# A change to a kernel

A Trainium2 kernel in raw Bass. Each change is traced through the code before it is run; then its result is given, and at the end why.

## The inputs

From the reference program:

~~~python
D_MODEL = 1024
BATCH = 1
SEQ = 256
DEPTH = 2
GROUP_WIDTH = D_MODEL // 2
D_MIX = 3 * GROUP_WIDTH
ATTN_HEADS = 4
ATTN_HEAD_DIM = GROUP_WIDTH // (2 * ATTN_HEADS)
Q_BLOCK = 128
SSD_HEAD_DIM = 64
SSD_HEADS = GROUP_WIDTH // SSD_HEAD_DIM
SSD_GROUPS = 2
SSD_STATE = 128
SSD_CONV = 4
SSD_CHUNK = 128
SSD_XBC = GROUP_WIDTH + 2 * SSD_GROUPS * SSD_STATE
SC_WIDTH = GROUP_WIDTH
SC_CONV = 3
D_FF = 2816
N_EXPERTS = 8
TOP_K = 2
D_FF_EXPERT = 3584
MOE_BLOCK = 256
EPS = 1e-6
QK_WIDTH = ATTN_HEADS * 2 * ATTN_HEAD_DIM
IN_WIDTHS = (QK_WIDTH, QK_WIDTH, ATTN_HEADS * 2 * ATTN_HEAD_DIM,
             GROUP_WIDTH, SSD_XBC, SSD_HEADS,
             SC_WIDTH, SC_WIDTH, SC_WIDTH)
IN_COLS = sum(IN_WIDTHS)
IN_SPLITS = tuple(int(v) for v in np.cumsum(IN_WIDTHS)[:-1])
kernel_name = 'hymba_style_diffattn_ssd_shortconv_moe'
~~~

The reference program's inputs, by name, type and shape:

~~~text
x: float32 [1, 256, 1024]
c: float32 [1, 1024]
w_mod: float32 [2, 1024, 6144]
b_mod: float32 [2, 6144]
norm_mix_pre: float32 [2, 1024]
norm_mix_post: float32 [2, 1024]
norm_ffn_pre: float32 [2, 1024]
norm_ffn_post: float32 [2, 1024]
w_in: float32 [2, 1024, 4616]
w_out: float32 [2, 1536, 1024]
lambda_qk: float32 [2, 4, 64]
attn_subln: float32 [2, 128]
ssd_conv_w: float32 [2, 4, 1024]
ssd_conv_b: float32 [2, 1024]
ssd_dt_bias: float32 [2, 8]
ssd_a_log: float32 [2, 8]
ssd_d: float32 [2, 8]
ssd_norm: float32 [2, 512]
sconv_w: float32 [2, 3, 512]
ffn_w1: float32 [1, 1024, 2816]
ffn_w3: float32 [1, 1024, 2816]
ffn_w2: float32 [1, 2816, 1024]
moe_router: float32 [1, 1024, 8]
moe_w1: float32 [1, 8, 1024, 3584]
moe_w3: float32 [1, 8, 1024, 3584]
moe_w2: float32 [1, 8, 3584, 1024]
~~~

## The kernel

This version passes the check below. Parts that the changes do not touch are left out, as marked.

~~~python
import math
from contextlib import ExitStack
import concourse.bass as bass
from concourse import mybir
ALU = mybir.AluOpType
ACT = mybir.ActivationFunctionType
AX = mybir.AxisListType
F32 = mybir.dt.float32
F32R = mybir.dt.float32r
I32 = mybir.dt.int32
U32 = mybir.dt.uint32
P = 128
EPS = 1e-6
NEG = -1e30
D = 1024
SEQ = 256
DEPTH = 2
GW = D // 2
HEADS = 4
HD = GW // (2 * HEADS)
SH, SP_, SG, SN = 8, 64, 2, 128
XBC = GW + 2 * SG * SN
SCONV, CCONV = 3, 4
FF = 2816
NE = 8
FE = 3584
KT = D // P
TT = SEQ // P
NM = 6 * KT
OFF = dict(q=0, k=GW, v=2 * GW, z=3 * GW, xbc=4 * GW, dt=4 * GW + XBC)
# ... lines 31 to 33 left out
SLOT = 2048
RING = 6
STAGES = 3
JSTAGES = 6
LEAD = 3
FCH = 512
NCH = FE // FCH
JOB_SLOTS = NCH * 6
EXTRA = 4
COL_RANK = [NE - 1, 0, 0, 3, 4, 5, 6, 1, 2]
COL_BIG, COL_SMALL, COL_LOOP = 1, 3, 7
NCOL = len(COL_RANK) + EXTRA
SMALL = 64
NSMALL = 4
NOTHER = NE - 2 - NSMALL
LOOP_MIN, LOOP_MAX = 1 + NOTHER, 1 + NOTHER + EXTRA
G_SLOTS = (1 + NSMALL) * JOB_SLOTS
NQ = FF // 256
NMOD = NM // 2
FIRST_MOD = 2 * KT // 2
PE_MODS = (1, 3, 5)
OUTS = [("xbc", 0), ("xbc", 1), ("xbc", 2), ("xbc", 3), ("q", 0), ("k", 0), ("v", 0), ("v", 1),
        ("q", 1), ("k", 1), ("gc", 0), ("u", 0), ("gb", 0), ("gc", 1), ("u", 1), ("gb", 1),
        ("z", 0), ("z", 1)]
NOUT = len(OUTS)
TOKEN_MAJOR = ("v", "z")
WOUT_ORDER = [4, 5, 0, 1, 2, 3]
MIX_STEP = [1, 2, 3, 3, 4, 4]
NU = HEADS * TT
BESIDE = {
# ... lines 64 to 76 left out
BEHIND = {
# ... lines 78 to 93 left out
WITHIN = {0: [("ssdn", 0), ("tile", 8)], 1: [("tile", 9)], 2: [("ssdT", 0), ("tile", 10)], 3: [("tile", 11)]}
TILES = {"mix0": [(0, i) for i in range(8, 20)],
         "ffn": [(0, i) for i in range(20, 24)] + [(1, i) for i in range(15)],
         "mix1": [(1, i) for i in range(15, 24)]}
LATE = TILES["mix0"][8:]
SUM_AT = [6, 8, 9, 10, 11, 12, 13, 14, 16]
LATE_SUM_AT = [2, 3, 4, 4]
FINS = {(0, 0): (0, 8), (0, 1): (8, 16), (0, 2): (16, 20), (0, 3): (20, 24),
        (1, 0): (0, 15), (1, 1): (15, 24)}
def group():
    small = []
    for c in range(NSMALL * NCH):
        small += [("S", "w1", c, 0), ("S", "w1", c, 1), ("S", "w3", c, 0), ("S", "w3", c, 1)]
        if c:
            small += [("S", "w2", c - 1, 0), ("S", "w2", c - 1, 1)]
    small += [("S", "w2", NSMALL * NCH - 1, 0), ("S", "w2", NSMALL * NCH - 1, 1)]
    slots = []
    for ch in range(NCH):
        behind = [4, 2 if ch == 0 else 4, 3, 5, 4, 4] if ch < NCH - 1 else [6, 6, 6, 6, 2, 0]
        for (kind, half), n in zip([("w1", 0), ("w1", 1), ("w3", 0), ("w3", 1), ("w2", 0), ("w2", 1)], behind):
            slots.append(("B", kind, ch, half))
            slots += small[:n]
            del small[:n]
    assert not small and len(slots) == G_SLOTS
    return slots
GROUP = group()
AT = {slot: g for g, slot in enumerate(GROUP)}
LAST_C = NSMALL * NCH - 1
def steps_at(*steps):
    table = {}
    for g, step in steps:
        table.setdefault(min(g, G_SLOTS - 1), []).append(step)
    return table
def s_at(c):
    return max(AT["S", "w3", c, 1], AT["S", "w2", c - 1, 1] if c else 0)
def b_at(ch):
    return AT["B", "w3", ch, 1] + 2
def sum_at(j):
    return AT["S", "w2", NCH * j + NCH - 1, 1]
def lag(c):
    return 1 if c == LAST_C else 2
def half_order(ch):
    return (1, 0) if ch == NCH - 1 else (0, 1)
PLACES_C = 22
CS, BS = range(NSMALL * NCH), range(NCH)
GROUP_PE = steps_at(*[(s_at(c), ("sT", c)) for c in CS], *[(s_at(NCH * j - 1), ("rows", j)) for j in range(1, NSMALL)],
                    *[(b_at(ch), ("bT", ch)) for ch in BS], *[(sum_at(j) + 3, ("sum", j)) for j in range(NSMALL - 1)],
                    (sum_at(NSMALL - 1), ("next", 0)),
                    (G_SLOTS, ("sum", NSMALL - 1)))
GROUP_ACT = steps_at((2, ("y0", 0)),
                     *[(AT["S", "w3", c, 0] + 2, ("s1", c)) for c in CS], *[(AT["S", "w3", c, 1] + 2 + (c < LAST_C), ("s3", c)) for c in CS],
                     *[(s_at(c) + lag(c) + (c < LAST_C), ("silu", c)) for c in CS], *[(s_at(NCH * j - 1) + 3, ("rows", j)) for j in range(1, NSMALL)],
                     *[(s_at(c) + lag(c) + 1 + (c < LAST_C), ("hi", c)) for c in CS],
                     *[(AT["B", "w3", ch, 0] + 2, ("bsilu", ch)) for ch in BS], *[(b_at(ch) + 2, ("bhi", ch)) for ch in BS],
                     *[(sum_at(j) + 2, ("raw", j)) for j in range(NSMALL - 1)],
                     *[(sum_at(j) + 5, ("sum", j)) for j in range(NSMALL - 1)],
                     (G_SLOTS, ("next", 0)), (G_SLOTS, ("raw", NSMALL - 1)))
GROUP_DVE = steps_at(*[(s_at(c) + lag(c), ("act", c)) for c in CS], *[(s_at(NCH * j - 1) + 2, ("rows", j)) for j in range(1, NSMALL)],
                     *[(s_at(c) + lag(c) + 1, ("lo", c)) for c in CS],
                     *[(AT["B", "w3", ch, 1] + 2, ("bact", ch)) for ch in BS], *[(b_at(ch) + 2, ("blo", ch)) for ch in BS],
                     *[(AT["B", "w2", ch, 1] + 3, ("bsum", ch)) for ch in BS],
                     (14, ("gates", 0)), (50, ("back", 0)),
                     (s_at(PLACES_C - 2) + 2, ("select", 0)), (AT["S", "w3", PLACES_C + 1, 0], ("places", 0)),
                     (G_SLOTS, ("next", 0)))
def by_pe(l, i):
    return l == 0 and i in PE_MODS
def schedule():
    s = []
    staged = [DEPTH * (NOUT + len(WOUT_ORDER)) + 3 * NQ]
    def split(l=0):
        if staged[0]:
            staged[0] -= 1
            s.append(("split", l, 0))
    def mods(l, a, b):
        for i in range(a, b):
            if by_pe(l, i):
                continue
            s.append(("mod", l, i))
            if by_pe(l, i + 1):
                s.append(("pemod", l, i + 1))
            s.append(("modcol", l, i))
# ... lines 175 to 185 left out
        def steps(names):
            for name, j in names:
                s.append(("mod",) + tiles[j] if name == "tile" else (name, l, j))
# ... lines 189 to 245 left out
RMS = ["pre_mix", "ssd", "attn", "post_mix", "pre_ffn", "post_ffn"]
WIDE = ["pre_mix", "post_mix", "pre_ffn", "post_ffn"]
RMS_OF = dict(pre_mix=D, ssd=GW // SG, attn=2 * HD, post_mix=D, pre_ffn=D, post_ffn=D)
def lam_init(layer):
    return 0.8 - 0.6 * math.exp(-0.3 * layer)
def build(nc, x, c, w_mod, b_mod, norm_mix_pre, norm_mix_post, norm_ffn_pre, norm_ffn_post,
# ... lines 252 to 254 left out
    def k_rows(w, k0, nk, col, n):
        return w.rearrange("(t p) n -> p t n", p=P)[:, k0:k0 + nk, col:col + n]
    def out_slot(l, i):
        kind, half = OUTS[i]
        if kind in TOKEN_MAJOR:
            return k_rows(w_in[l], half * 4, 4, OFF[kind], 512)
        return k_rows(w_in[l], 0, KT, OFF[kind] + 256 * half, 256)
    SCHED = schedule()
# ... lines 263 to 268 left out
    ND = len(staged_src)
# ... lines 270 to 282 left out
    NS = len(stream)
# ... lines 284 to 287 left out
    JOB = []
# ... lines 289 to 294 left out
    def slot_of(kind, ch):
        return JOB.index((kind, ch, 1))
# ... lines 297 to 299 left out
    def job_source(e, kind, ch, half):
        if kind == "w2":
            return w2_v[bass.ds(e, 1), :, ch * 4 + half * 2:ch * 4 + half * 2 + 2, :].rearrange("e p t n -> (e p) t n")
        v = w1_v if kind == "w1" else w3_v
        return v[bass.ds(e, 1), :, half * 4:half * 4 + 4, ch * FCH:(ch + 1) * FCH].rearrange("e p t n -> (e p) t n")
    with ExitStack() as ctx:
        def sb(name, shape, dt=F32, stack=ctx):
            return stack.enter_context(nc.sbuf_tensor(name, shape, dt))
        def sem(name):
            return ctx.enter_context(nc.semaphore(name))
# ... lines 310 to 336 left out
        ident = sb("ident", [P, P])
# ... lines 338 to 367 left out
        PADX = CCONV - 1
        PADU = SCONV - 1
# ... lines 370 to 435 left out
        rows = m("rows", [P, TT, 2], I32)
# ... lines 437 to 441 left out
        fold = m("fold", [P, SMALL])
        sx = m("sx", [P, KT, 2 * SMALL], F32R)
        s_up, s_gate = gate_row[:, 0:FCH], gate_row[:, FCH:]
        s_silu, s_act = m_silu[:, 0:FCH // 2], m_silu[:, FCH // 2:]
# ... lines 446 to 451 left out
        h_rows = nc.dram_tensor("tokens", (SEQ, D), F32, kind="Internal").ap()
        y_rows = nc.dram_tensor("moe_rows", ((NCOL + 1) * P, D), F32, kind="Internal").ap()
        ps = ctx.enter_context(nc.psum_tensor("ps", [P, 8, 512], F32))
        def pair(b):
            return ps[:, b:b + 2, :].rearrange("p b n -> p (b n)")
        def mod_bank(l, i):
            if (l, i) in LATE:
                return 6
            return 3 if l and (l, i) in TILES["ffn"] else 2
        mod_order = [(l, i) for name, l, i in SCHED if name == "modcol"]
        assert mod_order == [(l, i) for name, l, i in SCHED if name == "mod"]
        FIN_AT = {fin: n + 1 for n, fin in enumerate((l, i) for name, l, i in SCHED if name == "modfin")}
        SSDB = 3
        DTC, ACC, ALC, CBC = 0, 16, 32, 256
        def norm_bank(l, s, g):
            return (0, 1, 4, 5)[g] if (l, s) == (1, 0) else 4 + g
        def grow_bank(l, i):
            return 4 if i == 0 else 6 if l else 0
        LGB, RB = 2, 3
        UPB, GATEB, TPB, YB = 0, 1, 2, 4
        XB, IDXB = [3, 6], 7
        SUP, SGATE = 6, 7
        def ahead(job):
            return 0 if isinstance(job, int) else job * JOB_SLOTS + G_SLOTS
        def ahead_landed(job):
            return 0 if isinstance(job, int) else job * (16 * JOB_SLOTS // RING) + 16 * G_SLOTS // RING
        PART = SLOT // 2
        def parts_of(i, job=0):
            here = 0 if isinstance(job, int) else job * (2 * JOB_SLOTS) + 2 * G_SLOTS
            return [here + (ND + 2 * i + part + 1) for part in range(2)]
        def columns(part):
            return slice(part * PART, (part + 1) * PART)
        GN, GD = NS + JOB_SLOTS, ND + JOB_SLOTS
        landed = [sem(f"weights_landed{i}") for i in range(RING)]
# ... lines 486 to 585 left out
        rows_cleared = sem("rows_cleared")
        rows_ready = sem("rows_ready")
        y_landed = [sem(f"y_landed{t}") for t in range(TT)]
        stored = sem("stored")
        gsel_ready = sem("gsel_ready")
        gx_done, gx_hi, gx_lo = sem("gx_done"), sem("gx_hi"), sem("gx_lo")
        s_out, s_tp, s_sl, s_ac, s_th, s_tl = (sem(n) for n in ("s_out", "s_tp", "s_sl", "s_ac", "s_th", "s_tl"))
        b_sl, b_ac, b_tp, b_th, b_tl, b_done, b_out = (sem(n) for n in (
            "b_sl", "b_ac", "b_tp", "b_th", "b_tl", "b_done", "b_out"))
        sraw_ready, ssum_done, ssum_out = sem("sraw_ready"), sem("ssum_done"), sem("ssum_out")
        g_kept = sem("g_kept")
        s_free = sem("s_free")
        block = ctx.enter_context(nc.Block())
        def through(name, l, i):
            return staged_at[name, l, i] + 1
        def rq(l, name):
            return l * len(RMS) + RMS.index(name)
        def block_of(l, name, t):
            return TT * (len(WIDE) * l + WIDE.index(name)) + t + 1
        def col(tile, row):
            return pcol[:, tile * P + row:tile * P + row + 1]
        def cols(tile, row, n):
            return pcol[:, tile * P + row:tile * P + row + n]
        ROW_BMOD = 8
        GAIN = {"pre_mix": 0, "post_mix": 16, "pre_ffn": 32, "post_ffn": 48}
        ROW_CW = 64
        ROW_CB, ROW_SW, ROW_SN, ROW_AS = 0, 16, 40, 48
        DT_BIAS, A_LOG, D_SKIP = range(3)
        NOUT_Z = OUTS.index(("z", 1)) + 1
        NOUT_V = OUTS.index(("v", 1)) + 1
        NOUT_GB = OUTS.index(("gb", 1)) + 1
        @block.sync
        def _(sp):
            sp.dma_start(c_raw[:], c.rearrange("b (t p) -> p (b t)", p=P), allow_slow_non_contiguous=True).then_inc(c_landed, 16)
            for n, (_, _, src) in enumerate(stream):
                if n == 2:
# ... lines 622 to 627 left out
            def load_expert(job, e):
                for i, (kind, ch, half) in enumerate(JOB):
                    s = (NS + i) % RING
                    sp.wait_ge(st_used, ahead(job) + (ND + i - RING + 1))
                    src = job_source(e, kind, ch, half)
                    sp.dma_start(ring[:, s, :].rearrange("p (a b) -> p a b", a=src.shape[1]),
                                 src).then_inc(landed[s], 16)
# ... lines 635 to 652 left out
        def _(pool):
# ... lines 654 to 674 left out
            def serve_rms(l, name, n):
                r = rq(l, name)
                pool.wait_ge(ss_ready, 2 * l + (1 if name == "attn" else 2))
                nc.gpsimd.tensor_scalar(msq[:, r, 0:n], sumsq[:, r, 0:n], 1.0 / RMS_OF[name], EPS, ALU.mult, ALU.add)
                nc.gpsimd.drain()
                nc.gpsimd.tensor_tensor(rstd[:, r, 0:n], msq[:, r, 0:n], neghalf[:, 0:n],
                                        ALU.pow).then_inc(rstd_ready, 1)
            def serve_blocks(l, name):
                r = rq(l, name)
                for t in range(TT):
                    pool.wait_ge(xs_ready, block_of(l, name, t))
                    nc.gpsimd.tensor_scalar(msq[:, r, t:t + 1], sumsq[:, r, t:t + 1], 1.0 / D, EPS, ALU.mult, ALU.add)
                    nc.gpsimd.drain()
                    nc.gpsimd.tensor_tensor(rstd[:, r, t:t + 1], msq[:, r, t:t + 1], neghalf[:, 0:1],
                                            ALU.pow).then_inc(xr_ready, 1)
# ... lines 690 to 706 left out
            def fetch():
                pool.indirect_dma_start(xg[:], None, h_rows[:, :], bass.IndirectOffsetOnAxis(ap=xidx[:, 0:1], axis=0)
                                        ).then_inc(xg_landed, 16)
# ... lines 710 to 713 left out
            for j in range(NSMALL - 1):
                row = (COL_SMALL + j + 1) * P
                pool.wait_ge(ssum_out, j + 1)
                pool.dma_start(y_rows[row:row + SMALL, :], s_sum[0:SMALL, :]).then_inc(g_kept, 16)
                pool.wait_ge(g_kept, 16 * (j + 1))
                nc.gpsimd.drain().then_inc(s_free, 1)
# ... lines 720 to 728 left out
            with pool.Fori(1, n_jobs) as job:
# ... lines 730 to 737 left out
                nc.gpsimd.tensor_tensor(tick[:], neghalf[:, 0:1], neghalf[:, 0:1], ALU.mult).then_inc(y_free, 1)
            pool.wait_ge(g_kept, 16 * (NSMALL - 1 + TT))
            pool.wait_ge(rows_ready, 1)
            for t in range(TT):
# ... lines 742 to 747 left out
        def _(act):
            act.wait_ge(c_landed, 16)
            nc.scalar.activation(c_act[:], c_raw[:], ACT.Silu).then_inc(c_ready, 1)
            act.wait_ge(zeroed, 1)
            loads = [(0, ROW_BMOD, b_mod.rearrange("l (t p) -> (l t) p", p=P)),
# ... lines 753 to 773 left out
            def squares(l, name, parts, scratch):
                r = rq(l, name)
                for i, a in enumerate(parts):
                    if i and i % len(scratch) == 0:
                        nc.scalar.drain()
                    nc.scalar.activation(scratch[i % len(scratch)], a, ACT.Square, accum_out=sumsq[:, r, i:i + 1])
                nc.scalar.drain().then_inc(ss_ready, 1)
            def square_block(l, name, t, a):
                nc.scalar.activation(xn[:, t, :], a, ACT.Square, accum_out=sumsq[:, rq(l, name), t:t + 1])
                nc.scalar.drain().then_inc(xs_ready, 1)
            def copy_projection(l, i):
# ... lines 785 to 791 left out
                if kind == "z":
                    nc.scalar.activation(sz[:], ps[:, 0:TT, :], ACT.Silu).then_inc(proj_out, 2)
                    return
                two = slice(2 * half, 2 * half + 2)
# ... lines 796 to 799 left out
            for name, l, i in SCHED:
# ... lines 801 to 825 left out
                elif name == "conv_out":
                    act.wait_ge(conv_acc, 4 * l + i + 1)
                    nc.scalar.activation(convT[:, 2 * i:2 * i + 2, :], cacc[:], ACT.Silu).then_inc(conv_done, 1)
                elif name == "dt_sp":
                    act.wait_ge(dt_a, 2 * l + 1)
# ... lines 831 to 908 left out
                elif name == "up":
# ... lines 910 to 912 left out
                    nc.scalar.activation(f_silu[:], ps[:, 0, :].rearrange("p (j n) -> p j n", j=2),
                                         ACT.Silu).then_inc(f_sl, 1)
                elif name == "gate":
                    act.wait_ge(f_ac, i + 1)
                    nc.scalar.copy(f_hi[:, i % 2], f_act[:]).then_inc(f_h, 1)
            def gathered_hi(job, banks=XB):
                for g in range(2):
                    act.wait_ge(xt_done, job * 2 + (g + 1))
                    nc.scalar.copy(xe_hi[:, 4 * g:4 * g + 4, :],
                                   ps[:, banks[g], :].rearrange("p (k n) -> p k n", k=4)).then_inc(xh_ready, 1)
            def gathered_small(n, bank):
                act.wait_ge(gx_done, n)
                nc.scalar.copy(sx[:, :, 0:SMALL], ps[:, bank, :].rearrange("p (k n) -> p k n", k=KT)).then_inc(gx_hi, 1)
            def gathered_big(n, x_hi):
                for g in range(2):
                    act.wait_ge(gx_done, n + g)
                    nc.scalar.copy(x_hi[:, 4 * g:4 * g + 4, :],
                                   ps[:, XB[g], :].rearrange("p (k n) -> p k n", k=4)).then_inc(gx_hi, 1)
            def split_of(job, i):
                n = NS + i
                act.wait_ge(landed[n % RING], ahead_landed(job) + 16 * (n // RING + 1))
                act.wait_ge(st_used, ahead(job) + (ND + i - JSTAGES + 1))
                for part in map(columns, range(2)):
                    nc.scalar.copy(jst_hi[i % JSTAGES][:, part], ring[:, n % RING, part]).then_inc(hi_ready, 1)
            act.wait_ge(st_used, ND)
            for i in range(2):
# ... lines 939 to 949 left out
            def expert(job, first):
                def split(i):
                    split_of(job, i)
                def silu(ch):
                    act.wait_ge(st_used, ahead(job) + (ND + slot_of("w1", ch) + 1))
                    if ch:
                        act.wait_ge(m_ac, job * NCH + ch)
                    nc.scalar.activation(m_silu[:], ps[:, UPB, :], ACT.Silu).then_inc(m_sl, 1)
                def transposed(ch):
                    act.wait_ge(m_tp, job * NCH + (ch + 1))
                    nc.scalar.copy(a_hi[:, ch % 2], ps[:, TPB, :].rearrange("p (k n) -> p k n", k=4)).then_inc(m_th, 1)
# ... lines 961 to 969 left out
                for ch in range(1, NCH + 1):
# ... lines 971 to 983 left out
                    else:
# ... lines 985 to 987 left out
                        else:
                            gathered_hi(job + 1)
            expert(0, True)
            act.wait_ge(routed, 1)
            n_jobs = act.value_load(njob[0:1, 0:1], min_val=LOOP_MIN, max_val=LOOP_MAX)
            for g in range(G_SLOTS):
                n = GN + g
                act.wait_ge(landed[n % RING], 16 * (n // RING + 1))
                act.wait_ge(st_used, GD + g - JSTAGES + 1)
                for part in map(columns, range(2)):
                    nc.scalar.copy(jst_hi[g % JSTAGES][:, part], ring[:, n % RING, part]).then_inc(hi_ready, 1)
                for step, c in GROUP_ACT.get(g, ()):
                    if step == "y0":
                        act.wait_ge(st_used, GD)
                        act.wait_ge(y_free, 1)
                        nc.scalar.copy(y_e[:], pair(YB)).then_inc(ye_out, 1)
                    elif step == "s1":
                        act.wait_ge(st_used, GD + AT["S", "w1", c, 1] + 1)
                        if c:
                            act.wait_ge(s_tp, c)
                        nc.scalar.copy(s_up, ps[:, SUP, :]).then_inc(s_out, 1)
                    elif step == "s3":
                        act.wait_ge(st_used, GD + AT["S", "w3", c, 1] + 1)
                        if c:
                            act.wait_ge(s_tp, c)
                        nc.scalar.copy(s_gate, ps[:, SGATE, :]).then_inc(s_out, 1)
                    elif step == "silu":
                        act.wait_ge(s_tp, c + 1)
                        if c:
                            act.wait_ge(s_ac, c)
                        nc.scalar.activation(s_silu, ps[:, SGATE, 0:FCH // 2], ACT.Silu).then_inc(s_sl, 1)
                    elif step == "hi":
                        act.wait_ge(s_ac, c + 1)
                        if c:
                            act.wait_ge(st_used, GD + AT["S", "w2", c - 1, 1] + 1)
                        nc.scalar.copy(sa[:, :, 0:SMALL], s_act.rearrange("p (k n) -> p k n", n=SMALL)).then_inc(s_th, 1)
                    elif step == "rows":
                        gathered_small(5 + c, SUP)
                    elif step == "raw":
                        act.wait_ge(st_used, GD + sum_at(c) + 1)
# ... lines 1028 to 1030 left out
                    elif step == "sum":
                        act.wait_ge(ssum_done, c + 1)
                        if c:
                            act.wait_ge(s_free, c)
                        nc.scalar.copy(s_sum[0:SMALL, :], pair(YB)[0:SMALL, :]).then_inc(ssum_out, 1)
                    elif step == "bsilu":
                        act.wait_ge(st_used, GD + AT["B", "w1", c, 1] + 1)
                        if c:
                            act.wait_ge(b_tp, TT * c)
                        for t in range(TT):
                            nc.scalar.activation(m_act[:, t, :], ps[:, t, :], ACT.Silu).then_inc(b_sl, 1)
                    elif step == "bhi":
                        if c:
                            act.wait_ge(st_used, GD + AT["B", "w2", c - 1, 1] + 1)
                        for t in range(TT):
                            act.wait_ge(b_tp, TT * c + t + 1)
# ... lines 1047 to 1058 left out
        def _(dve):
            nc.vector.memset(praw[:], 0.0).then_inc(zeroed, 1)
            def per_head(a):
                return a.unsqueeze(2).to_broadcast([P, SH, SP_])
            def heads(a):
                return a.rearrange("p (h n) -> p h n", h=SH)
            def raw(a):
                return a.bitcast(F32)
# ... lines 1067 to 1082 left out
            def normalised(l, s):
                name = ("pre_mix", "pre_ffn")[s]
                r = rq(l, name)
                for t in range(TT):
                    dve.wait_ge(xr_ready, block_of(l, name, t))
                    nc.vector.tensor_scalar(xn[:, t, :], x_tok[:, t, :], rstd[:, r, t:t + 1], None, ALU.mult)
                    nc.vector.drain().then_inc(xn_ready, 1)
            def gated(t, part, gate):
                nc.vector.tensor_tensor(xn[:, t, :], part, gate[:], ALU.mult)
                nc.vector.drain()
            def added(l, name, t):
                dve.wait_ge(xr_ready, block_of(l, name, t))
                nc.vector.scalar_tensor_tensor(out=x_tok[:, t, :], in0=xn[:, t, :], scalar=rstd[:, rq(l, name), t:t + 1],
                                               in1=x_tok[:, t, :], op0=ALU.mult, op1=ALU.add)
                nc.vector.drain().then_inc(x_ready, 1)
            def post_norm(l, s):
                name = ("post_mix", "post_ffn")[s]
                dve.wait_ge(grow_ready, 2 * l + s + 1)
                for t in range(TT):
                    dve.wait_ge(xs_ready, block_of(l, name, t))
                    gated(t, pair(4 * s + 2 * t), gate_ffn if s else gate_row)
                    added(l, name, t)
# ... lines 1105 to 1351 left out
            def split_of(job, i):
                n = NS + i
                for part, count in zip(map(columns, range(2)), parts_of(i, job)):
                    dve.wait_ge(hi_ready, count)
                    nc.vector.tensor_tensor(ring_lo[:, n % RING, part], ring[:, n % RING, part],
                                            raw(jst_hi[i % JSTAGES][:, part]), ALU.subtract).then_inc(lo_ready, 1)
            def select(table, column, places=posj):
                for t in range(TT):
                    one = lambda a: a[:, t, bass.ds(column, 1)]
                    nc.vector.tensor_scalar(sel[:, t, :], iota[:], one(places), one(table), ALU.is_equal, ALU.mult)
                nc.vector.drain().then_inc(sel_ready, 1)
            def select_group():
                dve.wait_ge(y_free, 1)
                for j, column in enumerate([COL_BIG + 1, COL_BIG] + [COL_SMALL + j for j in range(NSMALL)]):
                    n = P if j < G_SMALL else SMALL
                    for t in range(TT):
                        one = lambda a: a[:, t, column:column + 1]
                        nc.vector.tensor_scalar(gsel[:, j, t, 0:n], iota[:, 0:n], one(posj), one(mskj), ALU.is_equal, ALU.mult)
                nc.vector.drain().then_inc(gsel_ready, 1)
            def places(job):
                dve.wait_ge(pos_ready, job)
                nc.vector.tensor_copy(xidx[:], ps[:, IDXB, 0:1]).then_inc(xidx_ready, 1)
            def gathered_lo(job, banks=XB):
                for g in range(2):
                    dve.wait_ge(xh_ready, job * 2 + (g + 1))
                    nc.vector.tensor_tensor(xe_lo[:, 4 * g:4 * g + 4, :],
                                            ps[:, banks[g], :].rearrange("p (k n) -> p k n", k=4),
                                            raw(xe_hi[:, 4 * g:4 * g + 4, :]), ALU.subtract).then_inc(xl_ready, 1)
            def gathered_small(n, bank):
                dve.wait_ge(gx_hi, n)
                nc.vector.tensor_tensor(sx[:, :, SMALL:], ps[:, bank, :].rearrange("p (k n) -> p k n", k=KT),
                                        raw(sx[:, :, 0:SMALL]), ALU.subtract).then_inc(gx_lo, 1)
            def gathered_big(n, x_hi, x_lo):
                for g in range(2):
                    dve.wait_ge(gx_hi, n + g)
                    nc.vector.tensor_tensor(x_lo[:, 4 * g:4 * g + 4, :],
                                            ps[:, XB[g], :].rearrange("p (k n) -> p k n", k=4),
                                            raw(x_hi[:, 4 * g:4 * g + 4, :]), ALU.subtract).then_inc(gx_lo, 1)
# ... lines 1390 to 1463 left out
            def by_column(table, by_expert):
                nc.vector.memset(table[:, :, NCOL:], 0.0)
                for t in range(TT):
                    nc.vector.tensor_tensor(pick[:, t], by_expert[:, t, :].unsqueeze(1).to_broadcast([P, NCOL, NE]),
                                            ohk[:], ALU.mult)
                nc.vector.drain()
                nc.vector.tensor_reduce(table[:, :, 0:NCOL], pick[:], AX.X, ALU.add)
                nc.vector.drain()
            def places_by_column():
                by_column(mskj, msk)
                by_column(posj, pose)
                nc.vector.tensor_tensor(posj[:, :, 0:NCOL], posj[:, :, 0:NCOL],
                                        shift[:].unsqueeze(1).to_broadcast([P, TT, NCOL]), ALU.subtract)
                nc.vector.drain()
# ... lines 1478 to 1527 left out
            def expert(job, first):
                def split(i):
                    split_of(job, i)
                def product(ch):
                    dve.wait_ge(m_sl, job * NCH + (ch + 1))
                    dve.wait_ge(st_used, ahead(job) + (ND + slot_of("w3", ch) + 1))
                    nc.vector.tensor_tensor(m_act[:, ch % 2, :], m_silu[:], ps[:, GATEB, :], ALU.mult).then_inc(m_ac, 1)
                def transposed(ch):
                    dve.wait_ge(m_th, job * NCH + (ch + 1))
                    nc.vector.tensor_tensor(a_lo[:, ch % 2], ps[:, TPB, :].rearrange("p (k n) -> p k n", k=4), raw(a_hi[:, ch % 2]),
                                            ALU.subtract).then_inc(m_tl, 1)
                for i in range(2 if first else 0, 4):
                    split(i)
                for ch in range(1, NCH + 1):
# ... lines 1542 to 1571 left out
                    else:
# ... lines 1573 to 1575 left out
                        else:
                            gathered_lo(job + 1)
            expert(0, True)
            dve.wait_ge(routed, 1)
            n_jobs = dve.value_load(njob[0:1, 0:1], min_val=LOOP_MIN, max_val=LOOP_MAX)
            for g in range(G_SLOTS):
                n = GN + g
                for part, count in zip(map(columns, range(2)), parts_of(JOB_SLOTS + g)):
                    dve.wait_ge(hi_ready, count)
                    nc.vector.tensor_tensor(ring_lo[:, n % RING, part], ring[:, n % RING, part],
                                            raw(jst_hi[g % JSTAGES][:, part]), ALU.subtract).then_inc(lo_ready, 1)
                for step, c in GROUP_DVE.get(g, ()):
                    if step == "act":
                        dve.wait_ge(s_sl, c + 1)
                        if c:
                            dve.wait_ge(s_th, c)
                        nc.vector.tensor_tensor(s_act, s_silu, ps[:, SGATE, FCH // 2:], ALU.mult)
                        nc.vector.drain().then_inc(s_ac, 1)
                    elif step == "lo":
                        dve.wait_ge(s_th, c + 1)
                        nc.vector.tensor_tensor(sa[:, :, SMALL:], s_act.rearrange("p (k n) -> p k n", n=SMALL),
                                                raw(sa[:, :, 0:SMALL]), ALU.subtract).then_inc(s_tl, 1)
                    elif step == "rows":
                        gathered_small(5 + c, SUP)
                    elif step == "bact":
                        dve.wait_ge(st_used, GD + AT["B", "w3", c, 1] + 1)
                        for t in range(TT):
                            dve.wait_ge(b_sl, TT * c + t + 1)
# ... lines 1604 to 1609 left out
                    elif step == "bsum":
                        for n_half, t in enumerate(half_order(c)):
                            if n_half == 0:
                                dve.wait_ge(b_done, c + 1)
                            else:
                                dve.wait_ge(st_used, GD + AT["B", "w2", c, 1] + 1)
                            part = pair(2 - 2 * t)
                            if c == 0:
                                nc.vector.tensor_copy(b_sum[:, t, :], part).then_inc(b_out, 1)
                            else:
                                nc.vector.tensor_tensor(b_sum[:, t, :], part, b_sum[:, t, :], ALU.add).then_inc(b_out, 1)
                    elif step == "gates":
                        gates()
# ... lines 1623 to 1655 left out
        def _(pe):
            used = [0]
            def weights(l, name, i):
                k = used[0]
                used[0] += 1
                pe.wait_ge(lo_ready, k + 1)
                a = staged_src[k].shape[1]
                return [s.rearrange("p (a b) -> p a b", a=a)
                        for s in (st_hi[k % STAGES][:], ring_lo[:, stream_of[k] % RING, :])]
            mm = nc.tensor.matmul
            def product(dst, left, right, start, stop):
                (lh, ll), (rh, rl) = left, right
                mm(dst, lh, rh, start=start, stop=False)
                mm(dst, lh, rl, start=False, stop=False)
                return mm(dst, ll, rh, start=False, stop=stop)
            pe.wait_ge(consts, 1)
            pe.wait_ge(zeroed, 1)
            def mix_parts(tile, t):
                s = slice(t * P, (t + 1) * P)
                if tile < 4:
                    return att_hi[:, tile, s], att_lo[:, tile, s]
                if tile >= 8:
                    return sc_hi[:, tile - 8, s], sc_lo[:, tile - 8, s]
                return h_hi[:, tile, s], h_lo[:, tile, s]
            def blocks_last(by_block):
                pairs = [(t, k) for k in range(2) for t in range(TT)]
                return sorted(pairs) if by_block else pairs
            def keep_busy(bank, n):
                for _ in range(n):
                    mm(ps[:, bank, :], ident_r[:], mask_r[:].unsqueeze(1).to_broadcast([P, 4, P]), start=True, stop=True)
            n_mcol = n_pemod = 0
            for name, l, i in SCHED:
# ... lines 1688 to 1772 left out
                elif name == "cum":
                    pe.wait_ge(dt_ready, l + 1)
                    for t in range(TT):
                        mm(ps[:, SSDB, ACC + SH * t:ACC + SH * (t + 1)], upper[:], dA[:, t, :], start=True, stop=True)
                    mm(ps[:, SSDB, ALC:ALC + SH], ones[:], dA[:, 0, :], start=True, stop=True).then_inc(cum_done, 1)
                elif name == "tok":
                    pe.wait_ge(conv_done, 4 * l + 4)
# ... lines 1780 to 1929 left out
            mm(ps[:, RB, 32:40], ones[:], msk[:, 0, :], start=True, stop=False)
            mm(ps[:, RB, 32:40], ones[:], msk[:, 1, :], start=False, stop=True).then_inc(pos_done, 1)
            def places(job):
                pe.wait_ge(sel_ready, job + 1)
                for t in range(TT):
                    last = mm(ps[:, IDXB, 0:1], sel[:, t, :], tok_id[:, t:t + 1], start=(t == 0), stop=(t == TT - 1))
                last.then_inc(pos_ready, 1)
            def gather_small(j, bank):
                for kt in range(KT):
                    for t in range(TT):
                        last = mm(ps[:, bank, kt * SMALL:(kt + 1) * SMALL], h_tok[:, t, kt * P:(kt + 1) * P],
                                  gsel[:, G_SMALL + j, t, 0:SMALL], start=(t == 0), stop=(t == TT - 1))
                last.then_inc(gx_done, 1)
            def gather_big(j):
                for g in range(2):
                    for k in range(4):
                        kt = 4 * g + k
                        for t in range(TT):
                            last = mm(ps[:, XB[g], k * P:(k + 1) * P], h_tok[:, t, kt * P:(kt + 1) * P], gsel[:, j, t, :],
                                      start=(t == 0), stop=(t == TT - 1))
                    last.then_inc(gx_done, 1)
            def gather(job, banks=XB):
                pe.wait_ge(xg_landed, job * 16)
                for g in range(2):
                    for k in range(4):
                        kt = 4 * g + k
                        last = nc.tensor.transpose(ps[:, banks[g], k * P:(k + 1) * P], xg[:, kt * P:(kt + 1) * P], ident[:])
                    last.then_inc(xt_done, 1)
            pe.wait_ge(htok_h, 4)
            pe.wait_ge(sel_ready, 1)
            for g in range(2):
# ... lines 1961 to 1965 left out
                last.then_inc(xt_done, 1)
            def both(bank, left, rh, rl, start, stop):
                if not stop:
                    mm(ps[:, bank, :], left, rh, start=start, stop=False)
                last = mm(ps[0:SMALL, bank, :], left[:, 0:SMALL], rl, start=False, stop=False)
                return mm(ps[:, bank, :], left, rh, start=False, stop=True) if stop else last
            def expert(job, first=False):
                slot = [0]
                def job_weights(kind):
                    i = slot[0]
                    assert JOB[i][0] == kind
                    slot[0] += 1
                    a = 2 if kind == "w2" else 4
                    return [s.rearrange("p (a b) -> p a b", a=a)
                            for s in (jst_hi[i % JSTAGES][:], ring_lo[:, (NS + i) % RING, :])], parts_of(i, job)
                def transpose(ch):
                    pe.wait_ge(m_ac, job * NCH + (ch + 1))
                    for k in range(4):
                        last = nc.tensor.transpose(ps[:, TPB, k * P:(k + 1) * P], m_act[:, ch % 2, k * P:(k + 1) * P], ident[:])
                    last.then_inc(m_tp, 1)
# ... lines 1986 to 2032 left out
            for g, (who, kind, c, h) in enumerate(GROUP):
# ... lines 2034 to 2039 left out
                if who == "B" and kind != "w2":
                    if c and h == 0:
                        pe.wait_ge(b_out, TT * c)
                    for t, (x_hi, x_lo) in enumerate(((xe_hi, xe_lo), (xb_hi, xb_lo))):
                        for k in range(4):
                            if t == 0 and k % 2 == 0:
                                pe.wait_ge(lo_ready, parts[k // 2])
                            kt = 4 * h + k
                            last = product(ps[:, t + (0 if kind == "w1" else 2), :], (x_hi[:, kt, :], x_lo[:, kt, :]),
                                           (wh[:, k, :], wl[:, k, :]), kt == 0, kt == KT - 1)
                elif who == "B":
# ... lines 2051 to 2058 left out
                                last = product(ps[:, 2 - 2 * t + half, :], (a_hi[:, t, kk, :], a_lo[:, t, kk, :]),
                                               (wh[:, k, s], wl[:, k, s]), kk == 0, kk == 3)
                        if h and t == half_order(c)[0]:
                            last.then_inc(b_done, 1)
                elif kind != "w2":
                    if kind == "w1" and h == 0:
                        if c and c % NCH == 0:
                            pe.wait_ge(gx_lo, 5 + c // NCH)
                    if kind == "w3" and h == 0:
                        if c:
                            pe.wait_ge(s_ac, c)
                        if c == PLACES_C + 1:
                            places(1)
                            pe.wait_ge(xidx_ready, 1)
                    bank = SUP if kind == "w1" else SGATE
                    for k in range(4):
                        if k % 2 == 0:
                            pe.wait_ge(lo_ready, parts[k // 2])
                        kt = 4 * h + k
                        last = both(bank, sx[:, kt, :], wh[:, k, :], wl[:, k, :], kt == 0, kt == KT - 1)
                else:
                    if h == 0:
# ... lines 2081 to 2088 left out
                        for half in range(2):
                            s = slice(half * 512, (half + 1) * 512)
                            last = both(YB + half, sa[:, kk, :], wh[:, k, s], wl[:, k, s], c % NCH == 0 and kk == 0,
                                        c % NCH == NCH - 1 and kk == 3)
                last.then_inc(st_used, 1)
                for step, c in GROUP_PE.get(g, ()):
                    if step == "sT":
                        pe.wait_ge(s_out, 2 * c + 2)
                        for b, part in enumerate((s_up, s_gate)):
                            for k in range(4):
                                at = b * (FCH // 2) + k * SMALL
                                last = mm(ps[:, SGATE, at:at + SMALL], part[:, k * P:(k + 1) * P], fold[:], start=True, stop=True)
                        last.then_inc(s_tp, 1)
                    elif step == "rows":
                        gather_small(c, SUP)
                    elif step == "bT":
                        for t in range(TT):
                            pe.wait_ge(b_ac, TT * c + t + 1)
                            for k in range(4):
                                last = nc.tensor.transpose(ps[:, t, k * P:(k + 1) * P], m_act[:, t, k * P:(k + 1) * P], ident[:])
                            last.then_inc(b_tp, 1)
                    elif step == "sum":
                        pe.wait_ge(sraw_ready, c + 1)
                        for half in range(2):
                            last = mm(ps[0:SMALL, YB + half, :], fold[:], s_raw[:, half * 512:(half + 1) * 512],
                                      start=True, stop=True)
                        last.then_inc(ssum_done, 1)
                    elif step == "next":
                        pe.wait_ge(s_ac, LAST_C + 1)
                        gather(1, [SGATE, SUP])
            pe.wait_ge(b_out, TT * NCH)
            with pe.Fori(1, n_jobs) as job:
# ... lines 2121 to 2134 left out
_INS = ["x", "c", "w_mod", "b_mod", "norm_mix_pre", "norm_mix_post", "norm_ffn_pre", "norm_ffn_post",
# ... lines 2136 to 2138 left out
_OUTS = [((1, SEQ, D), "float32")]
def kernel(**inputs):
# ... lines 2141 to 2146 left out
    for name in _INS:
        a = _np.ascontiguousarray(inputs[name])
        arrays[f"in_{name}_dram"] = a
        args.append(nc.dram_tensor(f"in_{name}_dram", a.shape, _mybir.dt.from_np(a.dtype), kind="ExternalInput").ap())
    for i, (shape, dtype) in enumerate(_OUTS):
        dt = _mybir.dt.from_np(_np.dtype(dtype))
        args.append(nc.dram_tensor(f"out_{i}_dram", shape, dt, kind="ExternalOutput").ap())
# ... lines 2154 to 2157 left out
~~~

## The check

Each version is built for the chip and then run in the instruction-level simulator with its race detector on. The run must end, and the outputs must be finite and agree with the reference within bounds. A version can fail by a data race, a semaphore race, a deadlock, NaN or inf, wrong values, a read of memory that it has not written, or a refusal by the build. The simulator fills memory that was never written with NaN and refuses most reads of bytes that still belong to an earlier tile.

## Change 1, to the kernel above

~~~diff
--- before.py
+++ after.py
@@ -109,7 +109,7 @@
     small += [("S", "w2", NSMALL * NCH - 1, 0), ("S", "w2", NSMALL * NCH - 1, 1)]
     slots = []
     for ch in range(NCH):
-        behind = [4, 2 if ch == 0 else 4, 3, 5, 4, 4] if ch < NCH - 1 else [6, 6, 6, 6, 2, 0]
+        behind = [3, 1 if ch == 0 else 3, 6, 6, 3, 3] if ch < NCH - 1 else [6, 6, 6, 6, 2, 0]
         for (kind, half), n in zip([("w1", 0), ("w1", 1), ("w3", 0), ("w3", 1), ("w2", 0), ("w2", 1)], behind):
             slots.append(("B", kind, ch, half))
             slots += small[:n]
@@ -127,7 +127,7 @@
 def s_at(c):
     return max(AT["S", "w3", c, 1], AT["S", "w2", c - 1, 1] if c else 0)
 def b_at(ch):
-    return AT["B", "w3", ch, 1] + 2
+    return AT["B", "w3", ch, 1] + 3
 def sum_at(j):
     return AT["S", "w2", NCH * j + NCH - 1, 1]
 def lag(c):
@@ -136,22 +136,23 @@
     return (1, 0) if ch == NCH - 1 else (0, 1)
 PLACES_C = 22
 CS, BS = range(NSMALL * NCH), range(NCH)
-GROUP_PE = steps_at(*[(s_at(c), ("sT", c)) for c in CS], *[(s_at(NCH * j - 1), ("rows", j)) for j in range(1, NSMALL)],
+GROUP_PE = steps_at(*[(AT["S", "w3", c, 1], ("sT1", c)) for c in CS], *[(s_at(c), ("sT3", c)) for c in CS], *[(s_at(NCH * j - 1), ("rows", j)) for j in range(1, NSMALL)],
                     *[(b_at(ch), ("bT", ch)) for ch in BS], *[(sum_at(j) + 3, ("sum", j)) for j in range(NSMALL - 1)],
                     (sum_at(NSMALL - 1), ("next", 0)),
                     (G_SLOTS, ("sum", NSMALL - 1)))
 GROUP_ACT = steps_at((2, ("y0", 0)),
-                     *[(AT["S", "w3", c, 0] + 2, ("s1", c)) for c in CS], *[(AT["S", "w3", c, 1] + 2 + (c < LAST_C), ("s3", c)) for c in CS],
-                     *[(s_at(c) + lag(c) + (c < LAST_C), ("silu", c)) for c in CS], *[(s_at(NCH * j - 1) + 3, ("rows", j)) for j in range(1, NSMALL)],
-                     *[(s_at(c) + lag(c) + 1 + (c < LAST_C), ("hi", c)) for c in CS],
-                     *[(AT["B", "w3", ch, 0] + 2, ("bsilu", ch)) for ch in BS], *[(b_at(ch) + 2, ("bhi", ch)) for ch in BS],
+                     *[(AT["S", "w1", c, 1] + 2, ("s1", c)) for c in CS], *[(AT["S", "w3", c, 1] + 2, ("s3", c)) for c in CS],
+                     *[(s_at(c) + lag(c), ("silu", c)) for c in CS], *[(s_at(NCH * j - 1) + 2, ("rows", j)) for j in range(1, NSMALL)],
+                     *[(s_at(c) + lag(c) + 1, ("hi", c)) for c in CS],
+                     *[(AT["B", "w1", ch, 1] + 2, ("bsilu", ch)) for ch in BS], *[(b_at(ch) + 2, ("bhi", ch)) for ch in BS],
                      *[(sum_at(j) + 2, ("raw", j)) for j in range(NSMALL - 1)],
                      *[(sum_at(j) + 5, ("sum", j)) for j in range(NSMALL - 1)],
                      (G_SLOTS, ("next", 0)), (G_SLOTS, ("raw", NSMALL - 1)))
-GROUP_DVE = steps_at(*[(s_at(c) + lag(c), ("act", c)) for c in CS], *[(s_at(NCH * j - 1) + 2, ("rows", j)) for j in range(1, NSMALL)],
+GROUP_DVE = steps_at(*[(AT["S", "w3", c, 1] + lag(c), ("add", c)) for c in CS],
+                     *[(s_at(c) + lag(c), ("act", c)) for c in CS], *[(s_at(NCH * j - 1) + 2, ("rows", j)) for j in range(1, NSMALL)],
                      *[(s_at(c) + lag(c) + 1, ("lo", c)) for c in CS],
                      *[(AT["B", "w3", ch, 1] + 2, ("bact", ch)) for ch in BS], *[(b_at(ch) + 2, ("blo", ch)) for ch in BS],
-                     *[(AT["B", "w2", ch, 1] + 3, ("bsum", ch)) for ch in BS],
+                     *[(AT["B", "w2", ch, 1] + 2, ("bsum", ch)) for ch in BS],
                      (14, ("gates", 0)), (50, ("back", 0)),
                      (s_at(PLACES_C - 2) + 2, ("select", 0)), (AT["S", "w3", PLACES_C + 1, 0], ("places", 0)),
                      (G_SLOTS, ("next", 0)))
@@ -476,6 +477,9 @@
         def ahead_landed(job):
             return 0 if isinstance(job, int) else job * (16 * JOB_SLOTS // RING) + 16 * G_SLOTS // RING
         PART = SLOT // 2
+        def halves(bank):
+            part = ps[:, bank, :].rearrange("p (k two n) -> p k two n", two=2, n=SMALL)
+            return part[:, :, 0, :], part[:, :, 1, :]
         def parts_of(i, job=0):
             here = 0 if isinstance(job, int) else job * (2 * JOB_SLOTS) + 2 * G_SLOTS
             return [here + (ND + 2 * i + part + 1) for part in range(2)]
@@ -589,6 +593,7 @@
         stored = sem("stored")
         gsel_ready = sem("gsel_ready")
         gx_done, gx_hi, gx_lo = sem("gx_done"), sem("gx_hi"), sem("gx_lo")
+        s_t1, s_ad = sem("s_t1"), sem("s_ad")
         s_out, s_tp, s_sl, s_ac, s_th, s_tl = (sem(n) for n in ("s_out", "s_tp", "s_sl", "s_ac", "s_th", "s_tl"))
         b_sl, b_ac, b_tp, b_th, b_tl, b_done, b_out = (sem(n) for n in (
             "b_sl", "b_ac", "b_tp", "b_th", "b_tl", "b_done", "b_out"))
@@ -1004,7 +1009,7 @@
                     elif step == "s1":
                         act.wait_ge(st_used, GD + AT["S", "w1", c, 1] + 1)
                         if c:
-                            act.wait_ge(s_tp, c)
+                            act.wait_ge(s_t1, c)
                         nc.scalar.copy(s_up, ps[:, SUP, :]).then_inc(s_out, 1)
                     elif step == "s3":
                         act.wait_ge(st_used, GD + AT["S", "w3", c, 1] + 1)
@@ -1012,10 +1017,8 @@
                             act.wait_ge(s_tp, c)
                         nc.scalar.copy(s_gate, ps[:, SGATE, :]).then_inc(s_out, 1)
                     elif step == "silu":
-                        act.wait_ge(s_tp, c + 1)
-                        if c:
-                            act.wait_ge(s_ac, c)
-                        nc.scalar.activation(s_silu, ps[:, SGATE, 0:FCH // 2], ACT.Silu).then_inc(s_sl, 1)
+                        act.wait_ge(s_ad, c + 1)
+                        nc.scalar.activation(s_silu, s_silu, ACT.Silu).then_inc(s_sl, 1)
                     elif step == "hi":
                         act.wait_ge(s_ac, c + 1)
                         if c:
@@ -1585,11 +1588,18 @@
                     nc.vector.tensor_tensor(ring_lo[:, n % RING, part], ring[:, n % RING, part],
                                             raw(jst_hi[g % JSTAGES][:, part]), ALU.subtract).then_inc(lo_ready, 1)
                 for step, c in GROUP_DVE.get(g, ()):
-                    if step == "act":
-                        dve.wait_ge(s_sl, c + 1)
+                    if step == "add":
+                        dve.wait_ge(s_t1, c + 1)
+                        nc.vector.tensor_tensor(s_silu.rearrange("p (k n) -> p k n", n=SMALL), *halves(SUP),
+                                                ALU.add).then_inc(s_ad, 1)
+                    elif step == "act":
+                        dve.wait_ge(s_tp, c + 1)
                         if c:
                             dve.wait_ge(s_th, c)
-                        nc.vector.tensor_tensor(s_act, s_silu, ps[:, SGATE, FCH // 2:], ALU.mult)
+                        nc.vector.tensor_tensor(s_act.rearrange("p (k n) -> p k n", n=SMALL), *halves(SGATE), ALU.add)
+                        nc.vector.drain()
+                        dve.wait_ge(s_sl, c + 1)
+                        nc.vector.tensor_tensor(s_act, s_silu, s_act, ALU.mult)
                         nc.vector.drain().then_inc(s_ac, 1)
                     elif step == "lo":
                         dve.wait_ge(s_th, c + 1)
@@ -2062,6 +2072,8 @@
                             last.then_inc(b_done, 1)
                 elif kind != "w2":
                     if kind == "w1" and h == 0:
+                        if c:
+                            pe.wait_ge(s_ad, c)
                         if c and c % NCH == 0:
                             pe.wait_ge(gx_lo, 5 + c // NCH)
                     if kind == "w3" and h == 0:
@@ -2092,14 +2104,18 @@
                                         c % NCH == NCH - 1 and kk == 3)
                 last.then_inc(st_used, 1)
                 for step, c in GROUP_PE.get(g, ()):
-                    if step == "sT":
+                    if step == "sT1":
+                        pe.wait_ge(s_out, 2 * c + 1)
+                        for k in range(4):
+                            last = nc.tensor.transpose(ps[:, SUP, k * P:(k + 1) * P], s_up[:, k * P:(k + 1) * P], ident[:])
+                        last.then_inc(s_t1, 1)
+                    elif step == "sT3":
                         pe.wait_ge(s_out, 2 * c + 2)
-                        for b, part in enumerate((s_up, s_gate)):
-                            for k in range(4):
-                                at = b * (FCH // 2) + k * SMALL
-                                last = mm(ps[:, SGATE, at:at + SMALL], part[:, k * P:(k + 1) * P], fold[:], start=True, stop=True)
+                        for k in range(4):
+                            last = nc.tensor.transpose(ps[:, SGATE, k * P:(k + 1) * P], s_gate[:, k * P:(k + 1) * P], ident[:])
                         last.then_inc(s_tp, 1)
                     elif step == "rows":
+                        pe.wait_ge(s_ad, NCH * c)
                         gather_small(c, SUP)
                     elif step == "bT":
                         for t in range(TT):
~~~

### Trace

1. The diff, hunk by hunk.
 - `behind`: small slots per big slot in GROUP, from which every AT position follows.
 - `b_at`: +2 becomes +3.
 - Step tables: `sT` splits into `sT1` and `sT3`; DVE gains `add`; several ACT steps and `bsum` move earlier.
 - `halves(bank)`: a view of a PSUM bank as [P, 4, 64] twice.
 - Semaphores `s_t1`, `s_ad`.
 - ACT: `s1` waits on `s_t1`; `silu` runs in place on `s_silu` after `s_ad`.
 - DVE: `add` reads SUP (bank 6) into `s_silu`; `act` reads SGATE (bank 7) into `s_act`, then multiplies.
 - PE: `w1` half 0 waits for `s_ad`; transposes into SUP and SGATE replace the `fold` matmuls; `rows` waits for `s_ad`.

2. Does GROUP still assert? `small` holds 4 + 27*6 + 2 = 168. The new lists give 22 for chunk 0, 24 for each of chunks 1 to 5, and 26 for the last: 22 + 120 + 26 = 168. With 42 big slots that is 210 = 5*42 = G_SLOTS. The assertion holds.

3. Positions. Chunk 0: B w1 at 0 and 4, w3 at 6 and 13, w2 at 20 and 24. Small c=0: w1 at 1, 2, w3 at 3, 5. c=1: 7, 8, 9, 10, then w2 of c=0 at 11, 12. So s_at(0)=5 and s_at(1)=12. c=6: w1 50+1=51 would be c=7; c=6 itself is 44 to 47, with w2 of c=5 at 48, 49, so s_at(6)=49. Last, c=27: w1 200, 201, w3 202, 203, w2 of c=26 at 204, 205, own w2 at 207, 208; s_at(27)=205.

4. Can the first trip deadlock? PE at g=5 runs `sT1`, which waits for `s_out` 1. ACT gives that in `s1` at g=4, after `st_used` GD+3. `sT3` waits for `s_out` 2, from `s3` at ACT g=7. ACT's split there needs `st_used` GD+2 (`GD + g - JSTAGES + 1`), and `s3` needs GD+6, which PE gave after slot 5. DVE at g=7 runs `add` before `act`, since `add` comes first in the table. ACT at g=7 runs `s3`, then `silu`, which waits for `s_ad` 1. `act` then has `s_tp` 1 and `s_sl` 1. PE slot 7 waits for `s_ad` 1, which DVE gives in that same iteration after releasing slot 7's low parts. This trip finishes.

5. Middle trip, c=6 with `rows` 1. PE slot 47 runs `sT1`; slot 49 runs `sT3` and then `rows`, which waits for `s_ad` 7. DVE gives 7 in `add` at 47+2=49, using `s_t1` 7 from slot 47. ACT at 51 runs `silu` and `rows`; DVE at 51 runs `act` and `rows`; PE slot 51 waits for `gx_lo` 6. None of those waits points past PE 49, so the order is acyclic. The `places` step at c=23 falls at slot 173; PE waits for `s_ac` 23, which is DVE's `act` at 171, and DVE's `places` at 173 then waits for PE's `pos_ready`. That closes too.

6. Last trip, c=27. `s1` at 203 and `s3` at 205; `sT1` at 203, `add` at 204, `sT3` at 205, `silu` and `act` at 206, `hi` and `lo` at 207, first use by w2 at 207. ACT may run up to six slots past PE's count, so 207 is reachable. The `next` gather into SGATE and SUP waits for `s_ac` 28, which DVE gives after its `add`. No cycle appears in the printed lines; `gates` and `back`, whose bodies are partly left out, are not judged.

7. Buffer reuse. SUP: w1 writes, `s1` reads, `sT1` overwrites after `s_out`, `add` reads after `s_t1`, and the next w1 waits for `s_ad`. SGATE: the next w3 waits for `s_ac`. `s_up` is rewritten only after `s_t1` c, `s_gate` after `s_tp` c. `s_silu` of c+1 is written by DVE after its own `act` of c, at a later iteration and past a drain. `act` of c waits for `s_th` c before it writes `s_act`, and `lo`'s earlier read on DVE is covered through PE, which waits for `s_tl` c before it gives `s_tp` c+1. The sum written into `s_act` is drained before the multiply reads it. Orders close.

8. Does the arithmetic replace `fold`? `both` leaves high-input rows in partitions 0 to 63 and low-input rows in 64 to 127. A transpose puts them in columns 0:64 and 64:128 of each block of 128; `p (k two n)` with k=4, two=2, n=64 covers 512 columns, and the two halves are what must be added. The intention is right. `ident` is [P, P], the same identity as for `bT`, and the outputs are fp32 PSUM words.

9. The big expert. `b_at(0)`=16; `bact` at DVE 15, `bT` at PE 16, `bhi` and `blo` at 18, w2 at 20. For the last chunk: w3 199, `bact` 201, `bT` 202, `bhi` and `blo` 204, w2 206. `bsilu` at w1 half 1 plus 2 still waits for `st_used` past that slot and for `b_tp` of the previous chunk. `bsum` of the last chunk is clamped to 209 and waits for slot 209, whose low parts DVE has already released. Nothing here fails.

10. Are the operands of the two new adds legal? The line is `nc.vector.tensor_tensor(s_silu.rearrange(...), *halves(SUP), ALU.add)`. `halves` returns `part[:, :, 0, :], part[:, :, 1, :]`, both slices of `ps`, so in0 and in1 are both PSUM tensor inputs, in one bank. The add on `*halves(SGATE)` has the same form. The Trainium skill's PSUM page says that a VectorE instruction may take at most one tensor input from PSUM, and that with two the chip reads the second as zeros without an error. Neither input is a pointer scalar, so the exemption does not apply. The removed code met the rule: `s_silu, ps[:, SGATE, FCH // 2:]` is one SBUF and one PSUM input, and the fold was done by PE.

11. The consequence. The instruction is traced on every build, at c=0 first. A build that enforces the operand rule refuses it. Otherwise, if zeros are read for the second half, the low-input part is lost from each up and gate product: finite, slightly less exact values, which might even stay within bounds. The Trainium skill does not say which tool catches this case.

12. Weighing. Schedule, semaphores and bank ownership close in the printed lines. The certain fault is the pair of VectorE adds with two PSUM inputs, present on every schedule and met before anything runs. The forecast is a refusal by the build, with a pass, should nothing enforce the rule, as the main alternative.

Verdict before the run: the build refuses it (chance of passing: 24 in 100).

### Result

The version was refused by the build.

~~~text
AssertionError: tensor_tensor: in0 and in1 cannot both be in PSUM; an instruction reads at most one non-scalar input from PSUM (copy one to SBUF first)
  line 2170, in kernel: build(nc, *args)
  line 1061, in build: @block.vector
  line 1593, in _: nc.vector.tensor_tensor(s_silu.rearrange("p (k n) -> p k n", n=SMALL), *halves(SUP),
~~~

## Trying a fix

Step 10 found this fault: `tensor_tensor` at line 1593 takes both `*halves(SUP)` slices from PSUM. The `*halves(SGATE)` add is the same slip. A repair can bring one half to SBUF; each destination is free by then and can hold it, drained before the add.

~~~diff
--- before.py
+++ after.py
@@ -1591,11 +1591,18 @@
                     if step == "add":
                         dve.wait_ge(s_t1, c + 1)
-                        nc.vector.tensor_tensor(s_silu.rearrange("p (k n) -> p k n", n=SMALL), *halves(SUP),
-                                                ALU.add).then_inc(s_ad, 1)
+                        first, second = halves(SUP)
+                        total = s_silu.rearrange("p (k n) -> p k n", n=SMALL)
+                        nc.vector.tensor_copy(total, second)
+                        nc.vector.drain()
+                        nc.vector.tensor_tensor(total, first, total, ALU.add).then_inc(s_ad, 1)
                     elif step == "act":
                         dve.wait_ge(s_tp, c + 1)
                         if c:
                             dve.wait_ge(s_th, c)
-                        nc.vector.tensor_tensor(s_act.rearrange("p (k n) -> p k n", n=SMALL), *halves(SGATE), ALU.add)
+                        first, second = halves(SGATE)
+                        total = s_act.rearrange("p (k n) -> p k n", n=SMALL)
+                        nc.vector.tensor_copy(total, second)
+                        nc.vector.drain()
+                        nc.vector.tensor_tensor(total, first, total, ALU.add)
                         nc.vector.drain()
                         dve.wait_ge(s_sl, c + 1)
~~~

Each add now has one PSUM and one SBUF input, and the drain orders the copy before it. The copies run behind the same waits as the old adds, and `s_ad` and `s_ac` still rise only after both halves are read, so no semaphore count or buffer is added. The risk left is what the refusal hid: the moved steps, the transposes and the left-out waits have never run. The printed waits close, so a pass is likelier. Chance of passing: 77 in 100.

The patched version passed the check.

The check passed, so the build accepts both adds and the run raised no objection to the moved steps, the transposes or the new waits under that schedule. It does not prove each hunk alone, and the patched version was not run on a chip. The patch cures the fault. It keeps the whole of the change and adds only one copy and one drain for each of the two adds. The left-out waits had already run in the kernel above, which passes; what had not run was those waits together with this change.

## Why change 1 failed

The rule that decides the case is on the Trainium skill's PSUM page: a VectorE instruction may take at most one tensor input from PSUM, and the builder's assertion holds `tensor_tensor` to it while the kernel is traced. Before the change, the `fold` matmuls did the adding on the TensorEngine, so the product read only `ps[:, SGATE, FCH // 2:]` from PSUM and took `s_silu` from SBUF.

On a chip. The build refuses this version, so no program exists and nothing reaches a chip.

The trace in hindsight. The forecast of a refusal was right, and step 10 decided it by following `halves` to two slices of `ps` and setting that against the rule.

Step 11 left open whether the build enforces the rule; the message settles that it does. The refused build could not test the ordering and buffer findings of steps 4 to 9. The patched version passes with the same step tables and semaphores, so the simulator raised no objection to them there. That run also reached `gates` and `back`, which step 6 left unjudged because their bodies are partly left out.

To carry over. When a change adds a VectorE instruction with two tensor inputs, or gives one new operands, follow each operand through its helper to its memory, and count the PSUM tensor inputs: at most one is allowed. Copying one half into the SBUF destination and adding the other half there keeps the sum within the rule; the drain between them orders the add after the copy.
